# A change to a kernel

A Trainium2 kernel in Tile. Each change is traced through the code before it is run; then its result is given, and at the end why.

## The reference

~~~python
import numpy as np
def setup_inputs():
    batch, heads, seq, dim = 8, 12, 512, 64
    depth = int(np.log2(seq))
    return {
        "Q": np.random.randn(batch, heads, seq, dim).astype(np.float32),
        "K": np.random.randn(batch, heads, seq, dim).astype(np.float32),
        "V": np.random.randn(batch, heads, seq, dim).astype(np.float32),
    }
def reference(Q: np.ndarray, K: np.ndarray, V: np.ndarray) -> np.ndarray:
    batch, heads, seq, dim = Q.shape
    scale = 1.0 / np.sqrt(dim)
    mask = np.zeros((seq, seq))
    for i in range(seq):
        mask[i, i] = 1
        parent = i
        while parent > 0:
            parent = (parent - 1) // 2
            mask[i, parent] = 1
    scores = np.einsum('bhqd,bhkd->bhqk', Q, K) * scale
    scores = scores + (1 - mask) * (-1e9)
    weights = np.exp(scores - np.max(scores, axis=-1, keepdims=True))
    weights = weights / (np.sum(weights, axis=-1, keepdims=True) + 1e-10)
    return np.einsum('bhqk,bhkd->bhqd', weights, V).astype(np.float32)
import numpy as _np_drawn
_drawn = setup_inputs
def setup_inputs():
    _np_drawn.random.seed(105976188)
    return _drawn()
~~~

## The kernel

This version passes the check below.

~~~python
from contextlib import ExitStack
import numpy as np
import ml_dtypes
import concourse.bass as bass
import concourse.tile as tile
from concourse import bass_utils, mybir
from concourse._compat import with_exitstack
CODE = 2048.0
CODE_ROWS = 40
NOUT = 22
BEHIND = 48
UNITS = (
    ("A", 0), ("B", 0), ("L", 3), ("L", 1), ("A", 3), ("B", 3),
    ("T", 0), ("T", 3), ("T", 2), ("T", 1),
    ("A", 2), ("B", 2), ("L", 0), ("L", 2), ("A", 1), ("B", 1),
)
ROWS = {"T": 0, "L": 32, "A": 64, "B": 96}
TOP = 6
TILE2 = (0, 12, 10, 2)
SELF = (2, 3, 2, 3)
ORDER = (2, 0, 3, 1)
PLACE = (1, 3, 0, 2)
def _psum_unit(u):
    return 9 * (u % 2) + u // 2
def _slot_layout(t):
    found = sorted((_psum_unit(u), ROWS[kind]) for u, (kind, s) in enumerate(UNITS) if s == t)
    return [r for _, r in found], [u for u, _ in found]
def _nodes(u0):
    return np.concatenate(
        [4 * (ROWS[kind] + np.arange(32)) + t for kind, t in UNITS[u0:u0 + 4]]
    )
def _path(n):
    return [1.0 if c == "1" else -1.0 for c in bin(n + 1)[3:]]
def _mask_codes():
    k1 = np.zeros((64, 128), np.float32)
    q1 = np.zeros((64, 4, 128), np.float32)
    k2 = np.zeros((64, 128), np.float32)
    q2 = np.zeros((64, 4, 128), np.float32)
    def key(codes, row, bits, col, node):
        path = _path(node)
        assert len(path) <= bits
        codes[row:row + len(path), col] = np.array(path) * CODE
        codes[row + bits, col] = -len(path) * CODE
    def query(codes, row, bits, col, node):
        path = _path(node)[:bits]
        codes[(slice(row, row + len(path)),) + col] = path
        codes[(row + bits,) + col] = 1.0
    for c, node in enumerate(_nodes(TOP)):
        key(k1, 0, 7, c, node)
    for t in range(4):
        for c, node in enumerate(_nodes(TILE2[t])):
            key(k2, 10 * t, 9, c, node)
        for p in range(128):
            node = 4 * p + t
            query(q1, 0, 7, (PLACE[t], p), node)
            if p >= 32:
                query(q2, 10 * (SELF[t] if p < 64 else t), 9, (PLACE[t], p), node)
    return np.concatenate([k1, q1.reshape(64, -1), k2, q2.reshape(64, -1)], axis=1)
def _permutations():
    eye = np.eye(128, dtype=np.float32)
    out = [eye[:, r:r + 32] for r in (0, 64, 32, 96)]
    for t in range(4):
        out += [eye[:, r:r + 32] for r in _slot_layout(t)[0]]
    return np.concatenate(out, axis=1)
@with_exitstack
def kernel_body(
    ctx: ExitStack,
    tc: tile.TileContext,
    Q: bass.AP,
    K: bass.AP,
    V: bass.AP,
    out: bass.AP,
):
    nc = tc.nc
    B, H, S, D = Q.shape
    P = nc.NUM_PARTITIONS
    assert S == 512 and D == 64 and P == 128 and (B * H) % 4 == 0
    scale = float(1.0 / np.sqrt(D))
    NH = B * H
    NQ = NH // 4
    NP = 2 * NQ
    KB, VB = 8, 16
    assert NH % VB == 0
    fp32 = mybir.dt.float32
    bf16 = mybir.dt.bfloat16
    AF = mybir.ActivationFunctionType
    ALU = mybir.AluOpType
    Qr = Q.rearrange("b h (p t) d -> p (b h) (t d)", t=4)
    Kr = K.rearrange("b h (p t) d -> p (b h) (t d)", t=4)
    Vr = V.rearrange("b h (p t) d -> p (b h) (t d)", t=4)
    Or = out.rearrange("b h (p t) d -> p (b h) (t d)", t=4)
    perm_dram = nc.inline_tensor(_permutations().astype(ml_dtypes.bfloat16), name="tree_perms")
    code_dram = nc.inline_tensor(
        _mask_codes()[0:CODE_ROWS].astype(ml_dtypes.bfloat16), name="tree_codes"
    )
    ctx.enter_context(tc.manual_schedule())
    consts = ctx.enter_context(tc.tile_pool(name="consts", bufs=1))
    loads = ctx.enter_context(tc.tile_pool(name="loads", bufs=4))
    vloads = ctx.enter_context(tc.tile_pool(name="vloads", bufs=3))
    work = ctx.enter_context(tc.tile_pool(name="work", bufs=4))
    etpool = ctx.enter_context(tc.tile_pool(name="etpool", bufs=3))
    small = ctx.enter_context(tc.tile_pool(name="small", bufs=4))
    opool = ctx.enter_context(tc.tile_pool(name="opool", bufs=NOUT))
    psS = ctx.enter_context(tc.tile_pool(name="psS", bufs=1, space=bass.MemoryType.PSUM))
    psT = ctx.enter_context(tc.tile_pool(name="psT", bufs=1, space=bass.MemoryType.PSUM))
    psO = ctx.enter_context(tc.tile_pool(name="psO", bufs=1, space=bass.MemoryType.PSUM))
    ptile = consts.tile([P, 640], bf16)
    codes = consts.tile([P, 1280], bf16)
    first = {}
    for name, src in (("K", Kr), ("Q", Qr)):
        first[name] = consts.tile([P, 2, 4, D], fp32, name=f"first{name}")
    def first_load(eng, name, src):
        eng.dma_start(
            out=first[name][:, :, :, :].rearrange("p h t d -> p h (t d)"), in_=src[:, 0:2, :]
        )
    first_load(nc.sync, "K", Kr)
    nc.scalar.dma_start(out=ptile[:, :], in_=perm_dram.ap())
    first_load(nc.scalar, "Q", Qr)
    nc.sync.dma_start(out=codes[0:CODE_ROWS, :], in_=code_dram.ap())
    nc.sync.dma_start(out=codes[64:64 + CODE_ROWS, :], in_=code_dram.ap())
    qperm = ptile[:, 0:128]
    perms = [ptile[:, 128 + 128 * t:256 + 128 * t] for t in range(4)]
    k1code = codes[:, 0:128]
    q1code = codes[:, 128:640]
    k2code = codes[:, 640:768]
    q2code = codes[:, 768:1280]
    warm = small.tile([P, 1], fp32, name="warm")
    nc.vector.memset(warm[:, :], 0.0)
    nc.scalar.activation(out=warm[:, :], in_=warm[:, :], func=AF.Exp, scale=scale)
    NV = 2
    NE = 3
    vts, e2s = [], []
    for n in range(NE):
        e2_n = consts.tile([P, 2, 4, 128], bf16, name=f"e2_{n}")
        nc.vector.memset(e2_n[:, :, :, 0:32], 0.0)
        e2s.append(e2_n)
    for n in range(NV):
        vt_n = consts.tile([P, VB, 5, D + 2], bf16, name=f"vt{n}")
        nc.vector.memset(vt_n[:, :, :, D:D + 1], 1.0)
        vts.append(vt_n)
    qsts, ksts, vsts = {}, {}, {}
    qTs, kTs, kqps, obs, ets, ofs = {}, {}, {}, {}, {}, {}
    def load(kept, pool, name, size, src, h0, n):
        b = h0 // size
        if b not in kept:
            kept[b] = pool.tile([P, size, 4, D], bf16, name=name)
        nc.gpsimd.dma_start(
            out=kept[b][:, h0 % size:h0 % size + n, :, :].rearrange("p h t d -> p h (t d)"),
            in_=src[:, h0:h0 + n, :],
        )
    def load_qk(h0, n):
        load(ksts, loads, "kst", KB, Kr, h0, n)
        load(qsts, loads, "qst", KB, Qr, h0, n)
    def load_v(h0, n):
        load(vsts, vloads, "vst", VB, Vr, h0, n)
    def spread_top(o, h0=0, h1=VB):
        for j in range(4):
            nc.gpsimd.tensor_copy(
                out=vts[o % NV][32 * j:32 * j + 32, h0:h1, 0, 0:D],
                in_=vsts[o][0:32, h0:h1, UNITS[TOP + j][1], :],
            )
    def spread_leaves(o, r, h0, h1):
        p = 64 if r else 0
        nc.vector.tensor_copy(
            out=vts[o % NV][p:p + 64, h0:h1, 1 + r:4 + r:2, 0:D],
            in_=vsts[o][64:128, h0:h1, r:3 + r:2, :],
        )
    def spread_l7(o, quad, h0, h1):
        first, slot, step = ((2, 0, 3), (2, 2, -1), (1, 3, -3), (1, 1, 1))[quad]
        src = vsts[o][32:64, h0:h1, slot, :]
        src = bass.AP(
            src.tensor, src.offset, [list(src.ap[0]), list(src.ap[1]), [step * D, 2], [1, D]]
        )
        nc.vector.tensor_copy(
            out=vts[o % NV][32 * quad:32 * quad + 32, h0:h1, first:first + 3:2, 0:D], in_=src
        )
    def transpose_one(dst, i, a, t, units, st, perm):
        step = units[1] - units[0]
        if units[2] - units[1] == step:
            dst = dst[64 * a:64 * a + 64, units[0]:units[3] + 1:step, :]
        else:
            gap = units[2] - units[0]
            dst = dst[64 * a:64 * a + 64, units[0]:units[0] + 2 * gap, :].rearrange(
                "p (x y) c -> p x y c", x=2
            )[:, :, 0:2, :]
        nc.tensor.transpose(
            out=dst, in_=st[2 * i // KB][:, 2 * i % KB + a, t, :], identity=perm
        )
    def transpose(i):
        kqp = psT.tile([P, 2, 32, 32], bf16, name="kqp")
        kqps[i] = kqp
        for t in range(4):
            for a in range(2):
                transpose_one(kqp[:, 0, :, :], i, a, t, _slot_layout(t)[1], ksts, perms[t])
        for x, t in enumerate(ORDER):
            for a in range(2):
                transpose_one(
                    kqp[:, 1, :, :], i, a, t, [2 * x, 2 * x + 1, 2 * x + 9, 2 * x + 10],
                    qsts, qperm,
                )
    def evac(i):
        kq = work.tile([P, 2, 16, 32], bf16, name="kq")
        kTs[i] = kq[:, 0, :, :]
        qTs[i] = kq[:, 1, :, :].rearrange("p (t u) c -> p t (u c)", t=4)
        src = kqps[i][:, :, 0:18, :]
        src = bass.AP(
            src.tensor, src.offset,
            [list(src.ap[0]), [1024, 2], [32, 8], [9 * 32, 2], [1, 32]],
        )
        nc.vector.tensor_copy(
            out=kq[:, :, :, :].rearrange("p k (x y) c -> p k x y c", y=2), in_=src
        )
    def keys(i, a, u):
        return kTs[i][64 * a:64 * a + 64, u:u + 4, :].rearrange("p u c -> p (u c)")
    def scores1(i):
        sp = psS.tile([P, 2, 512], fp32, name="s1")
        for a in range(2):
            nc.tensor.matmul(
                out=sp[:, a, :], lhsT=k1code[64 * a:64 * a + CODE_ROWS, :],
                rhs=q1code[64 * a:64 * a + CODE_ROWS, :], start=True, stop=False,
            )
        for a in range(2):
            nc.tensor.matmul(
                out=sp[:, a, :], lhsT=keys(i, a, TOP),
                rhs=qTs[i][64 * a:64 * a + 64, :, :].rearrange("p t c -> p (t c)"),
                start=False, stop=True,
            )
        et = etpool.tile([P, 2, 4, 128], bf16, name="e1")
        nc.scalar.activation(
            out=et[:, :, :, :].rearrange("p a t c -> p (a t c)"),
            in_=sp[:, :, :].rearrange("p a c -> p (a c)"),
            func=AF.Exp, scale=scale,
        )
        ets[i] = et
    def scores2(i):
        sp = psS.tile([P, 2, 4, 128], fp32, name="s2")
        flat = sp[:, :, :, :].rearrange("p a t c -> p a (t c)")
        for a in range(2):
            nc.tensor.matmul(
                out=flat[:, a, 32:512], lhsT=k2code[64 * a:64 * a + CODE_ROWS, :],
                rhs=q2code[64 * a:64 * a + CODE_ROWS, 32:512], start=True, stop=False,
            )
        for t, lo, hi in ((2, 32, 192), (0, 192, 256), (3, 288, 448), (1, 448, 512)):
            for a in range(2):
                nc.tensor.matmul(
                    out=flat[:, a, lo:hi], lhsT=keys(i, a, TILE2[t]),
                    rhs=qTs[i][64 * a:64 * a + 64, :, :].rearrange("p t c -> p (t c)")[:, lo:hi],
                    start=False, stop=t == 1,
                )
        nc.scalar.activation(
            out=e2s[i % NE][:, :, :, 32:128].rearrange("p a t c -> p (a t) c"),
            in_=sp[:, :, :, 32:128].rearrange("p a t c -> p (a t) c"),
            func=AF.Exp, scale=scale,
        )
    def values(i):
        obs[i] = ob = psO.tile([P, 2, 512], fp32, name="ob")
        e1, e2, vt = ets[i], e2s[i % NE], vts[(2 * i // VB) % NV]
        def product(e, a, t, tile_v, lo=0, hi=128, **flags):
            nc.tensor.matmul(
                out=ob[lo:hi, a, 65 * t:65 * t + 65],
                lhsT=e[:, a, PLACE[t], lo:hi],
                rhs=vt[:, 2 * i % VB + a, tile_v, 0:D + 1],
                **flags,
            )
        for a in range(2):
            for t in range(4):
                product(e1, a, t, 0, start=t == 0, stop=False)
            for t in (2, 3):
                product(e2, a, t, 1 + t, start=False, stop=False)
        for a in range(2):
            for t in (0, 1):
                product(e2, a, t, 1 + SELF[t], 0, 64, start=False, stop=t == 1)
                product(e2, a, t, 1 + t, 64, 128, start=False, stop=t == 1)
    def norm(i):
        q, r = divmod(i, 2)
        if r == 0:
            ofs[q] = opool.tile([P, 4, 4, D], fp32, name="of")
        o4 = obs[i][:, :, 0:260].rearrange("p a (t c) -> p a t c", c=D + 1)
        rec = small.tile([P, 2, 4, 1], fp32, name="rec")
        nc.vector.reciprocal(out=rec[:, :, :, :], in_=o4[:, :, :, D:D + 1])
        nc.vector.tensor_tensor(
            out=ofs[q][:, 2 * r:2 * r + 2, :, :],
            in0=o4[:, :, :, 0:D],
            in1=rec[:, :, :, :].to_broadcast([P, 2, 4, D]),
            op=ALU.mult,
        )
    def store(eng, q, h0=0, n=4):
        eng.dma_start(
            out=Or[:, 4 * q + h0:4 * q + h0 + n, :],
            in_=ofs[q][:, h0:h0 + n, :, :].rearrange("p h t d -> p h (t d)"),
        )
    def pool_program():
        ops = [(load_qk, 2, 2), (load_v, 0, 4), (load_qk, 4, 4), (load_v, 4, 4)]
        ops += [(load_qk, 8, 4), (spread_top, 0, 0, 4), (load_v, 8, 8), (load_qk, 12, 4)]
        ops += [(spread_top, 0, 4, 8), (load_v, 16, 8), (load_qk, 16, 8), (spread_top, 0, 8, 16)]
        ops += [(load_v, 24, 8), (load_qk, 24, 8), (spread_top, 1, 0, 8)]
        ops += [(load_v, 32, 8), (load_v, 40, 8), (spread_top, 1, 8, 16), (load_qk, 32, 8)]
        stored = 0
        for h in range(40, NH, KB):
            ops.append((load_qk, h, KB))
            if h % VB == KB:
                if h + KB + VB <= NH:
                    ops += [(load_v, h + KB, KB), (load_v, h + VB, KB)]
                ops.append((spread_top, h // VB))
            while 4 * stored + 4 + BEHIND <= h + KB:
                ops.append((store, nc.gpsimd, stored))
                stored += 1
        ops += [(store, nc.gpsimd, q) for q in range(stored, NQ - 1)]
        return ops
    def ready(op, i):
        f, args = op[0], op[1:]
        if f is load_qk:
            return 2 * (i + 3) >= args[0] + args[1] - 4 * KB
        if f is load_v:
            return 2 * i >= args[0] + args[1] - 3 * VB
        if f is spread_top:
            return 2 * i >= VB * (args[0] + 1 - NV)
        return 2 * i >= 4 * (args[1] + 1)
    def spread_vector(i):
        todo = []
        if i == 0:
            todo = [(0, k, 0, 4) for k in range(6)]
        elif i == 1:
            todo = [(0, k, 4, 8) for k in range(6)]
        elif i in (2, 3):
            todo = [(0, k, 8, 16) for k in range(3 * i - 6, 3 * i - 3)]
        elif i < 12:
            todo = [(1, k, 8 * (i // 8), 8 * (i // 8) + 8) for k in ((0,), (1, 2), (3,), (4, 5))[i % 4]]
        elif i < 16:
            todo = [(2, k, 0, VB) for k in ((0,), (1, 2), (3,), (4, 5))[i % 4]]
        else:
            o, k = divmod(i + 6, 8)
            if 2 <= o < NH // VB and k < 6:
                todo = [(o, k, 0, VB)]
        for o, part, h0, h1 in todo:
            if part < 4:
                spread_l7(o, part, h0, h1)
            else:
                spread_leaves(o, part - 4, h0, h1)
    program = pool_program()
    def pool(i):
        while program and ready(program[0], i):
            op = program.pop(0)
            op[0](*op[1:])
    idle = consts.tile([P, 512], bf16)
    nc.vector.memset(idle[:, :], 0.0)
    spin = psS.tile([P, 2, 512], fp32, name="s1")
    for _ in range(7):
        nc.tensor.matmul(
            out=spin[:, 0, :], lhsT=idle[:, 0:128], rhs=idle[:, :], start=True, stop=True
        )
    for kept, name, src in ((ksts, "kst", "K"), (qsts, "qst", "Q")):
        kept[0] = loads.tile([P, KB, 4, D], bf16, name=name)
        nc.vector.tensor_copy(out=kept[0][:, 0:2, :, :], in_=first[src][:, :, :, :])
    pool(-1)
    transpose(0)
    evac(0)
    for i in range(NP + 1):
        if i < NP:
            scores1(i)
            scores2(i)
        if i >= 1:
            values(i - 1)
            norm(i - 1)
        for n in ([i + 1] if i < 2 else [3, 4] if i == 2 else [i + 2]):
            if n < NP:
                transpose(n)
                evac(n)
        spread_vector(i)
        pool(i)
        if i == NP - 1:
            store(nc.sync, NQ - 1, 0, 2)
    assert not program
    store(nc.sync, NQ - 1, 2, 1)
    store(nc.scalar, NQ - 1, 3, 1)
_INS = ['Q', 'K', 'V']
_OUTS = [((8, 12, 512, 64), 'float32')]
def kernel(**inputs):
    import numpy as _np
    import concourse.bacc as _bacc
    import concourse.tile as _tile
    from concourse import mybir as _mybir
    from concourse.bass_utils import run_bass_kernel_spmd as _run
    nc = _bacc.Bacc("TRN2", target_bir_lowering=False, num_devices=1)
    arrays, args = {}, []
    for name in _INS:
        a = _np.ascontiguousarray(inputs[name])
        if a.dtype.kind in "iu":
            a = a.astype(_np.int64)
        arrays[f"in_{name}_dram"] = a
        args.append(nc.dram_tensor(f"in_{name}_dram", a.shape, _mybir.dt.from_np(a.dtype), kind="ExternalInput").ap())
    for i, (shape, dtype) in enumerate(_OUTS):
        dt = _mybir.dt.from_np(_np.dtype(dtype))
        args.append(nc.dram_tensor(f"out_{i}_dram", shape, dt, kind="ExternalOutput").ap())
    with _tile.TileContext(nc) as tc:
        kernel_body(tc, *args)
    r = _run(nc, [arrays], core_ids=[0])
    got = tuple(r.results[0][f"out_{i}_dram"] for i in range(len(_OUTS)))
    return got[0]
~~~

## The check

Each version is built for the chip and then run in the instruction-level simulator with its race detector on. The run must end, and the outputs must be finite and agree with the reference within bounds. A version can fail by a data race, a semaphore race, a deadlock, NaN or inf, wrong values, a read of memory that it has not written, or a refusal by the build. The simulator fills memory that was never written with NaN and refuses most reads of bytes that still belong to an earlier tile. Tile gives a tile its slot at its first write; tiles of one tag take their slots in the order in which the code first writes them, while other ready work may be reordered; a deadlock over slots is found when the kernel is built.

## Change 1, to the kernel above

~~~diff
--- before.py
+++ after.py
@@ -8,7 +8,7 @@
 CODE = 2048.0
 CODE_ROWS = 40
 NOUT = 22
-BEHIND = 48
+BEHIND = 64
 UNITS = (
     ("A", 0), ("B", 0), ("L", 3), ("L", 1), ("A", 3), ("B", 3),
     ("T", 0), ("T", 3), ("T", 2), ("T", 1),
@@ -98,7 +98,7 @@
     loads = ctx.enter_context(tc.tile_pool(name="loads", bufs=4))
     vloads = ctx.enter_context(tc.tile_pool(name="vloads", bufs=3))
     work = ctx.enter_context(tc.tile_pool(name="work", bufs=4))
-    etpool = ctx.enter_context(tc.tile_pool(name="etpool", bufs=3))
+    etpool = ctx.enter_context(tc.tile_pool(name="etpool", bufs=4))
     small = ctx.enter_context(tc.tile_pool(name="small", bufs=4))
     opool = ctx.enter_context(tc.tile_pool(name="opool", bufs=NOUT))
     psS = ctx.enter_context(tc.tile_pool(name="psS", bufs=1, space=bass.MemoryType.PSUM))
@@ -128,7 +128,7 @@
     nc.vector.memset(warm[:, :], 0.0)
     nc.scalar.activation(out=warm[:, :], in_=warm[:, :], func=AF.Exp, scale=scale)
     NV = 2
-    NE = 3
+    NE = 4
     vts, e2s = [], []
     for n in range(NE):
         e2_n = consts.tile([P, 2, 4, 128], bf16, name=f"e2_{n}")
@@ -159,19 +159,19 @@
                 out=vts[o % NV][32 * j:32 * j + 32, h0:h1, 0, 0:D],
                 in_=vsts[o][0:32, h0:h1, UNITS[TOP + j][1], :],
             )
-    def spread_leaves(o, r, h0, h1):
+    def spread_leaves(o, r, h0, h1, on_scalar=0):
         p = 64 if r else 0
-        nc.vector.tensor_copy(
+        (nc.scalar.copy if on_scalar else nc.vector.tensor_copy)(
             out=vts[o % NV][p:p + 64, h0:h1, 1 + r:4 + r:2, 0:D],
             in_=vsts[o][64:128, h0:h1, r:3 + r:2, :],
         )
-    def spread_l7(o, quad, h0, h1):
+    def spread_l7(o, quad, h0, h1, on_scalar=0):
         first, slot, step = ((2, 0, 3), (2, 2, -1), (1, 3, -3), (1, 1, 1))[quad]
         src = vsts[o][32:64, h0:h1, slot, :]
         src = bass.AP(
             src.tensor, src.offset, [list(src.ap[0]), list(src.ap[1]), [step * D, 2], [1, D]]
         )
-        nc.vector.tensor_copy(
+        (nc.scalar.copy if on_scalar else nc.vector.tensor_copy)(
             out=vts[o % NV][32 * quad:32 * quad + 32, h0:h1, first:first + 3:2, 0:D], in_=src
         )
     def transpose_one(dst, i, a, t, units, st, perm):
@@ -290,18 +290,20 @@
             in_=ofs[q][:, h0:h0 + n, :, :].rearrange("p h t d -> p h (t d)"),
         )
     def pool_program():
-        ops = [(load_qk, 2, 2), (load_v, 0, 4), (load_qk, 4, 4), (load_v, 4, 4)]
-        ops += [(load_qk, 8, 4), (spread_top, 0, 0, 4), (load_v, 8, 8), (load_qk, 12, 4)]
-        ops += [(spread_top, 0, 4, 8), (load_v, 16, 8), (load_qk, 16, 8), (spread_top, 0, 8, 16)]
-        ops += [(load_v, 24, 8), (load_qk, 24, 8), (spread_top, 1, 0, 8)]
-        ops += [(load_v, 32, 8), (load_v, 40, 8), (spread_top, 1, 8, 16), (load_qk, 32, 8)]
+        ops = [(load_v, 0, 4), (load_qk, 2, 2), (load_qk, 4, 4), (load_v, 4, 4), (spread_top, 0, 0, 4)]
+        ops += [(load_qk, 8, 4), (load_v, 8, 8), (spread_top, 0, 4, 8), (load_qk, 12, 4), (load_qk, 16, 4)]
+        ops += [(spread_top, 0, 8, 16), (load_v, 16, 8), (load_qk, 20, 4), (load_qk, 24, 4), (load_v, 24, 8)]
+        ops += [(spread_top, 1, 0, 8), (load_qk, 28, 4), (load_v, 32, 8), (load_qk, 32, 8), (spread_top, 1, 8, 16)]
+        ops += [(load_v, 40, 8), (load_qk, 40, 8), (spread_top, 2, 0, 8)]
+        ops += [(load_v, 48, 8), (load_v, 56, 8), (load_qk, 48, 8), (spread_top, 2, 8, 16), (load_qk, 56, 8)]
+        ops += [(load_v, 64, 8), (load_v, 72, 8), (spread_top, 3), (load_qk, 64, 8)]
         stored = 0
-        for h in range(40, NH, KB):
+        for h in range(72, NH, KB):
             ops.append((load_qk, h, KB))
-            if h % VB == KB:
-                if h + KB + VB <= NH:
-                    ops += [(load_v, h + KB, KB), (load_v, h + VB, KB)]
-                ops.append((spread_top, h // VB))
+            if h == 72:
+                ops += [(load_v, 80, KB), (load_v, 88, KB), (spread_top, 4)]
+            if h == 88:
+                ops.append((spread_top, 5))
             while 4 * stored + 4 + BEHIND <= h + KB:
                 ops.append((store, nc.gpsimd, stored))
                 stored += 1
@@ -318,16 +320,14 @@
         return 2 * i >= 4 * (args[1] + 1)
     def spread_vector(i):
         todo = []
-        if i == 0:
-            todo = [(0, k, 0, 4) for k in range(6)]
-        elif i == 1:
-            todo = [(0, k, 4, 8) for k in range(6)]
-        elif i in (2, 3):
-            todo = [(0, k, 8, 16) for k in range(3 * i - 6, 3 * i - 3)]
-        elif i < 12:
-            todo = [(1, k, 8 * (i // 8), 8 * (i // 8) + 8) for k in ((0,), (1, 2), (3,), (4, 5))[i % 4]]
-        elif i < 16:
-            todo = [(2, k, 0, VB) for k in ((0,), (1, 2), (3,), (4, 5))[i % 4]]
+        deal = {
+            9: "1H01", 10: "1H23", 11: "1H45", 13: "2L01", 14: "2L23", 15: "2L45", 16: "2H012",
+            17: "2H345", 18: "3A0", 19: "3A1", 20: "3A2", 21: "3A3", 22: "3A4", 23: "3A5",
+        }
+        if i < 26:
+            for part in deal.get(i, "").split():
+                h0, h1 = {"L": (0, 8), "H": (8, 16), "A": (0, VB)}[part[1]]
+                todo += [(int(part[0]), int(k), h0, h1) for k in part[2:]]
         else:
             o, k = divmod(i + 6, 8)
             if 2 <= o < NH // VB and k < 6:
@@ -337,6 +337,12 @@
                 spread_l7(o, part, h0, h1)
             else:
                 spread_leaves(o, part - 4, h0, h1)
+    def early_copies(h0, n, k0, k1, on_scalar=0):
+        for k in range(k0, k1):
+            if k < 4:
+                spread_l7(h0 // VB, k, h0 % VB, h0 % VB + n, on_scalar)
+            else:
+                spread_leaves(h0 // VB, k - 4, h0 % VB, h0 % VB + n, on_scalar)
     program = pool_program()
     def pool(i):
         while program and ready(program[0], i):
@@ -352,20 +358,30 @@
     for kept, name, src in ((ksts, "kst", "K"), (qsts, "qst", "Q")):
         kept[0] = loads.tile([P, KB, 4, D], bf16, name=name)
         nc.vector.tensor_copy(out=kept[0][:, 0:2, :, :], in_=first[src][:, :, :, :])
-    pool(-1)
-    transpose(0)
-    evac(0)
-    for i in range(NP + 1):
+    act = {
+        "S": lambda i: (scores1(i), scores2(i)), "V": lambda i: (values(i), norm(i)),
+        "T": transpose, "E": evac, "P": pool, "C": early_copies,
+    }
+    for step in (
+        "P-1 T0 C0:4:0:2 E0 C0:4:2:4 S0 C0:4:4:6:1 T1 E1 S1 T2 E2 C4:4:0:4 V0 C4:4:4:6:1 S2 T3 E3 V1 P1",
+        "S3 T4 E4 V2 C8:8:0:3 P3",
+        "S4 C8:8:4:6:1 T5 E5 V3 C8:8:3:4 P4",
+        "S5 T6 E6 V4 C16:8:0:1 P5",
+        "S6 T7 E7 V5 C16:8:1:3 P6",
+        "S7 T8 E8 V6 C16:8:3:5 P7",
+        "S8 T9 E9 V7 C16:8:5:6 T10 E10 P8",
+    ):
+        for word in step.split():
+            act[word[0]](*(int(x) for x in word[1:].split(":")))
+    for i in range(9, NP + 1):
         if i < NP:
             scores1(i)
             scores2(i)
-        if i >= 1:
-            values(i - 1)
-            norm(i - 1)
-        for n in ([i + 1] if i < 2 else [3, 4] if i == 2 else [i + 2]):
-            if n < NP:
-                transpose(n)
-                evac(n)
+        values(i - 1)
+        norm(i - 1)
+        if i + 2 < NP:
+            transpose(i + 2)
+            evac(i + 2)
         spread_vector(i)
         pool(i)
         if i == NP - 1:
~~~

### Trace

**Step 1: hunks in order.**
1. `BEHIND` 48→64: gpsimd stores are emitted later; touches the `of` slots (22).
2. `etpool` bufs 3→4, tag `e1`.
3. `NE` 3→4: one more `e2_n` constant, index `i % 4`.
4. `spread_leaves`/`spread_l7` may issue `nc.scalar.copy`.
5. `pool_program` is re-listed; the loop starts at h=72.
6. `spread_vector` uses a `deal` table for i<26.
7. `early_copies` is new.
8. The first nine trips become scripted words; the loop starts at 9.

**Step 2: space.** Growth is 2048 (`e1`) + 2048 (`e2_3`) = 4096 bytes per partition. Sum: consts 1280+2560+4096+4×2048+2×10560+1024 = 38272; loads 32768; vloads 24576; kq 8192; e1 8192; of 22×4096 = 90112; small about 256. The total is about 202368 against about 212992 usable (the Trainium skill's SBUF page gives 208 KiB). About 10 KiB are left, and PSUM is unchanged.

**Step 3: coverage of the loads.** The qk list is 2–4, 4–8, 8–12, 12–16, 16–20, 20–24, 24–28, 28–32, then eights at 32, 40, 48, 56, 64, and the loop gives 72, 80, 88. Heads 0 and 1 come from `first`. V runs 0, 4, 8, 16, …, 72, then 80 and 88 at h=72. Tops: unit 0 in 0–4, 4–8, 8–16; units 1 and 2 in halves; 3, 4, 5 whole. Nothing is missing.

**Step 4: when the program pops.** `load_qk` needs 2(i+3) ≥ end−32, `load_v` needs 2i ≥ end−48, and a top needs 2i ≥ 16(o−1).
- P-1: everything through `(load_v, 24, 8)` (end 32); top 1 needs i≥0 and stops it.
- P1: top 1 low, qk28, v32, qk32 (8≥8), top 1 high, v40; qk40 needs i≥5.
- P5: qk40; top 2 waits for i=8.
- P8: top 2 low, v48, v56 (16≥16). Then i=9: qk48, top 2 high. i=13: qk56, v64. i=16: v72, top 3. i=17: qk64. i=21: qk72, v80. i=24: v88, top 4, stores 0–3. i=25: qk80, stores 4, 5. i=29: qk88. i=32: top 5, then the rest of the stores as they become ready. The last, q=22, needs 2i ≥ 92, i=46, so `assert not program` holds.

**Step 5: kst/qst slots (4).** Does a load take a slot whose old tile still has readers to come? kst4 (qk32) replaces kst0, read by T0–T3; step 0 traces `T3` before `P1`. kst5 (qk40, P5) replaces kst1, read by T4–T7, but at P5 only `T6` has been traced; `T7` stands in the next string. So the load must wait for a reader written after it.

Is that a cycle? A release depends on all accessors of a tile, so the load waits for T7 on the PE. T7 sits behind V4 and S6 on the PE and needs E6 for the single `kqp`. V4 needs `vts[0]` heads 8, 9: top 0 high (P-1) and the C8 copies (S3 and S4), all before qk40. S6 needs E6 (S5), the exps of trip 5 and V2. T7's data came from qk12 at P-1. C16 copies read vst1, loaded at P-1. Nothing on the path to T7 stands behind qk40 on gpsimd, so there is no cycle. The base has the same shape: its `pool(1)` emits qk32 into kst0's slot while `transpose(3)` is traced only at i=2, so the builder accepts such a wait.

Later loads: qk48 at 9 replaces kst2 (T11 traced at 9), qk56 at 13 (T15), qk64 at 17 (T19), qk72 at 21 (T23), qk80 at 25 (T27), qk88 at 29 (T31). All readers precede.

First uses: T20 at i=18 against qk40 at P5, T24 at 22 against qk48 at 9, T40 at 38 against qk80 at 25. All are in time.

**Step 6: vst slots (3).** vst3 (P8) replaces vst0; its last reader is `C8:8:3:4` in the S4 string. vst4 (i=13) replaces vst1; the last reader is "1H45" at i=11. vst5 (i=21) replaces vst2; last readers are "2H345" at 17 and top 2 high at 9. Sources exist before their copies: 2L at 13 reads v32 (P1), 3A at 18 reads v48/v56 (P8), unit 4 at 26–31 reads v64/v72, unit 5 at 34–39 reads v80/v88.

**Step 7: is every part of vt written before its product?** Unit 0 heads 0–3: `C0:4` with k 0:2, 2:4, 4:6, all before V0; heads 4–7: `C4:4` 0:4 and 4:6, before V0; heads 8–15: 0:3, 4:6, 3:4, finished in S4, while V4 is in S5. Unit 1 low: k 0, 1–2, 3–4, 5 by the S8 string; V8 runs at i=9. Unit 1 high ends at i=11; V12 is at 13. Unit 2 low 13–15, V16 at 17; high 16–17, V20 at 21. Unit 3 18–23, V24 at 25. Units 4 and 5 end at 31 and 39, before V32 (33) and V40 (41). Tops 2, 3, 4, 5 likewise precede.

Overwrites too early? Top 2 at P8 follows V7 in the same string; top 3 at i=16 follows values(15); 3A at 18 follows it; top 4 at 24 follows values(23); top 5 at 32 follows values(31). The ones column D is untouched, since writes end at `0:D`.

**Step 8: scripted order.** Each S follows its E: S0/E0, S1/E1, S2/E2, and S3…S8 have E from the string before. T10 is in S8 and the loop adds T11 at i=9; no index is doubled or skipped. Every T follows the previous E. V0–V7 are in the strings and values(8) is at i=9. e1 and e2 with four buffers: S4 reuses set 0 after V0; later S(i) follows V(i−2). kq(10) takes kq6's slot after S6. `int(x)` parses "-1" and the colon lists.

**Step 9: `nc.scalar.copy`.** It is used only with k 4:6, the leaves: bf16 SBUF to SBUF, 64 partitions from 64 to start 0 or 64, free dims (h, 2, 64), partition in dim 0. The skill's ScalarE pages allow a plain copy, and Copy is in every table set, so Exp survives. Readers and writers of vt across ACT, DVE, Pool and PE are ordered by Tile's tracked dependencies. ACT order: the copy after S0's exps needs only v0 data; no later item feeds it.

**Step 10: of slots.** of22 is first written at norm(44), i=45, over of0, whose store is emitted at 24; of23 over of1 likewise. Neither can stall.

**Step 11: weighing.** The riskiest access is qk40's write into kst1's slot before T7 is traced; the release that depends on every accessor, together with the gpsimd-free path to T7, closes it. Next is the new ScalarE copy, which is legal in memory, dtype and partitions. No fault was found, so a pass is forecast.

Verdict before the run: it passes the check (chance of passing: 90 in 100).

### Result

The version passed the check. It also gave the right result on a Trainium2 chip.

## Why change 1 passed

A near version read memory that it had not written, or went out of bounds:

~~~text
RuntimeError: Attempt to read data for sbuf tensor vt0_107 (id: 15) accessed memory that's partially uninitialized
~~~

From that version to this one:

~~~diff
--- before.py
+++ after.py
@@ -322,7 +322,6 @@
         todo = []
         deal = {
-            9: "1H01", 10: "1H23", 11: "1H45", 13: "2L01", 14: "2L23", 15: "2L45", 16: "2H01",
-            17: "2H23", 18: "2H4", 19: "2H5 3A0", 20: "3A1", 21: "3A2", 22: "3A3", 23: "3A4",
-            24: "3A5",
+            9: "1H01", 10: "1H23", 11: "1H45", 13: "2L01", 14: "2L23", 15: "2L45", 16: "2H012",
+            17: "2H345", 18: "3A0", 19: "3A1", 20: "3A2", 21: "3A3", 22: "3A4", 23: "3A5",
         }
         if i < 26:
@@ -366,10 +365,10 @@
     for step in (
         "P-1 T0 C0:4:0:2 E0 C0:4:2:4 S0 C0:4:4:6:1 T1 E1 S1 T2 E2 C4:4:0:4 V0 C4:4:4:6:1 S2 T3 E3 V1 P1",
-        "S3 T4 E4 V2 C8:8:0:2 P3",
-        "S4 T5 E5 V3 C8:8:2:4 P4",
-        "S5 T6 E6 V4 C8:8:4:6 P5",
-        "S6 T7 E7 V5 C16:8:0:2 P6",
-        "S7 T8 E8 V6 C16:8:2:4 P7",
-        "S8 T9 E9 V7 C16:8:4:6 T10 E10 P8",
+        "S3 T4 E4 V2 C8:8:0:3 P3",
+        "S4 C8:8:4:6:1 T5 E5 V3 C8:8:3:4 P4",
+        "S5 T6 E6 V4 C16:8:0:1 P5",
+        "S6 T7 E7 V5 C16:8:1:3 P6",
+        "S7 T8 E8 V6 C16:8:3:5 P7",
+        "S8 T9 E9 V7 C16:8:5:6 T10 E10 P8",
     ):
         for word in step.split():
~~~

The easiest place to break is `V4`, which reads heads 8 and 9 of `vt0` for the first time. In this version string S3 has `C8:8:0:3`, and S4 has `C8:8:4:6:1` and `C8:8:3:4`. All six copies of heads 8 to 15 therefore stand before `V4` in S5, and top 0 for those heads is emitted at `P-1`.

The near version dealt them as `C8:8:0:2`, `C8:8:2:4`, and then "S5 T6 E6 V4 C8:8:4:6 P5". The leaf copies came after the product that needs them. For heads 8 and 9, slots 1 and 3 on partitions 0 to 63 and slots 2 and 4 on partitions 64 to 127 were unwritten. The message names `vt0_107` as "partially uninitialized", which fits; it names no reader, but `values(4)` is the only product in the near version that is traced before the copies into the slots of `vt0` that it reads.

The deciding rule comes from the code: a read traced before its write has no writer to wait for. Moving the two leaf copies ahead of `V4` repairs it. The `deal` hunk does not bear on it: in both versions unit 2's high half ends by i=19, before `values(20)` at i=21.

The trace in hindsight. The forecast was right. Step 7 decided it: heads 8 to 15 "finished in S4, while V4 is in S5", exactly the order that the near version broke. One statement of step 7 is false: for heads 4 to 7 it puts both copies before V0, but in the step 0 string `C4:4:4:6:1` stands after `V0`. The conclusion holds all the same, since heads 4 and 5 are first read by `V2`, in the S3 string.

Step 11 ranked the qk40 slot wait as riskiest. The near version's failure lay instead in the copy order that step 7 had already closed. The pass settles the doubt of step 5: qk40, emitted at P5 before T7 is traced, builds and runs without deadlock. It also settles the space sum of step 2 and the ScalarE copies of step 9. The result was right on the chip as well.

To carry over. When copies into a persistent buffer are dealt out over hand-scripted steps, list for each first consumer every slot and partition range that it reads, and check that each writing copy stands earlier in the script, including within the same step string.
